# A change to a kernel

A Trainium2 kernel in Tile. Each change is traced through the code before it is run; then its result is given, and at the end why.

## The inputs

From the reference program:

~~~python
D_MODEL = 1024
BATCH = 1
SEQ = 256
DEPTH = 4
N_MIXERS = 3
D_FF = 2816
EPS = 1e-6
D_RNN = D_MODEL
RG_BLOCK = 128
RG_NBLOCKS = D_RNN // RG_BLOCK
RG_CONV = 4
RG_C = 8.0
FOX_HEADS = 16
FOX_HEAD_DIM = D_MODEL // FOX_HEADS
Q_BLOCK = 128
CV_KERNEL = 31
kernel_name = 'hybrid_rglru_fox_conformer_macaron'
~~~

The reference program's inputs, by name, type and shape:

~~~text
x: float32 [1, 256, 1024]
ffn_norm: float32 [4, 2, 1024]
ffn_w_in: float32 [4, 2, 1024, 5632]
ffn_w_out: float32 [4, 2, 2816, 1024]
mix_norm: float32 [4, 1024]
rg_w_in: float32 [2, 1024, 2048]
rg_conv_w: float32 [2, 4, 1024]
rg_conv_b: float32 [2, 1024]
rg_w_a: float32 [2, 8, 128, 128]
rg_b_a: float32 [2, 1024]
rg_w_x: float32 [2, 8, 128, 128]
rg_b_x: float32 [2, 1024]
rg_lambda: float32 [2, 1024]
rg_w_out: float32 [2, 1024, 1024]
fox_w_in: float32 [1, 1024, 3088]
fox_b_f: float32 [1, 16]
fox_q_norm: float32 [1, 64]
fox_k_norm: float32 [1, 64]
fox_w_out: float32 [1, 1024, 1024]
cv_w_in: float32 [1, 1024, 2048]
cv_b_in: float32 [1, 2048]
cv_dw_w: float32 [1, 31, 1024]
cv_dw_b: float32 [1, 1024]
cv_ln_g: float32 [1, 1024]
cv_ln_b: float32 [1, 1024]
cv_w_out: float32 [1, 1024, 1024]
cv_b_out: float32 [1, 1024]
~~~

## The kernel

This version passes the check below. Parts that the changes do not touch are left out, as marked.

~~~python
import numpy as np
import concourse.bass as bass
import concourse.tile as tile
from concourse import bacc as _bacc
from concourse import mybir
from concourse.bass_utils import run_bass_kernel_spmd as _run
from concourse.masks import make_identity
F32 = mybir.dt.float32
F32R = mybir.dt.float32r
I32 = mybir.dt.int32
AF = mybir.ActivationFunctionType
ALU = mybir.AluOpType
AX = mybir.AxisListType.X
PSUM = bass.MemoryType.PSUM
P = 128
D = 1024
KD = D // P
T = 256
TT = T // P
DEPTH = 4
FF = 2816
NF = FF // P
EPS = 1e-6
HEADS = 16
HD = 64
FPAD = 32
CK = 31
RK = 4
PADC = T + CK - 1
PADR = T + RK - 1
NEG = -1.0e30
SHARED = 3
CV_IN = (6, 7)
DVE_TAPS = [(0, 0, CK), (2, 0, CK), (5, 0, CK), (3, 15, 25)]
POOL_TAPS = [(1, 0, CK), (3, 0, 15), (4, 0, CK)]
PE_TAPS = [(3, 25, CK), (6, 0, CK), (7, 0, CK)]
MIXERS = [(i % 3, i // 3) for i in range(DEPTH)]
VEC = {}
# ... lines 39 to 50 left out
NVEC = _off
N_IN = DEPTH * 2 * NF + 2 * 8 + 12 + 8
N_OUT = DEPTH * 2 * NF + DEPTH * KD
class Feed:
    def __init__(self, nc, src, n, width, pool, raw_bufs, part_bufs, tag):
        self.nc, self.src, self.n, self.width = nc, src, n, width
        self.pool, self.raw_bufs, self.part_bufs, self.tag = pool, raw_bufs, part_bufs, tag
        self.raw, self.parts, self.plan, self.pieces = {}, {}, {}, {}
        self.nd = self.ns = self.nu = 0
    def load(self, upto):
        while self.nd < min(upto, self.n):
            t = self.pool.tile([P, self.width], F32, tag=self.tag + "r", bufs=self.raw_bufs,
                               name=f"{self.tag}r{self.nd}")
            for c in self.cuts(self.nd):
                self.nc.sync.dma_start(t[:, c], self.src[self.nd][:, c])
            self.raw[self.nd] = t
            self.nd += 1
    def cuts(self, i):
        n = self.pieces.get(i, 1)
        w = self.width // n
        return [slice(j * w, (j + 1) * w) for j in range(n)]
    def split_steps(self):
# ... lines 73 to 75 left out
        hi, lo = (self.pool.tile([P, self.width], F32R, tag=self.tag + x, bufs=self.part_bufs,
# ... lines 77 to 81 left out
        for c in self.cuts(i):
            if cast == "act":
                nc.scalar.activation(hi[:, c], raw[:, c], AF.Copy)
            else:
                nc.vector.tensor_copy(hi[:, c], raw[:, c])
            rest.tensor_tensor(lo[:, c], raw[:, c], hi[:, c].bitcast(F32), op=ALU.subtract)
            yield
    def split(self, upto):
        while self.ns < min(upto, self.n):
            for _ in self.split_steps():
                pass
    def take(self):
        self.split(self.nu + 1)
        r = self.parts.pop(self.nu)
        self.nu += 1
        return r
    def ahead(self, depth):
        self.split(self.nu + depth)
        self.load(self.ns + self.raw_bufs)
class Trunk:
    def __init__(self, nc, tc, ap, nsub):
        self.nc, self.tc, self.ap, self.nsub = nc, tc, ap, nsub
    def build(self, pools):
        nc = self.nc
        self.const, self.wpool, self.work, self.slab, self.psum = pools
        c = self.const
        self.fin = Feed(nc, self.ap["win"], N_IN, 2 * D, self.wpool, 2, 3, "wi")
        self.fout = Feed(nc, self.ap["wout"], N_OUT, D, self.wpool, 3, 3, "wo")
        self.x = [c.tile([P, 2, T], F32, name=f"x{b}") for b in range(4)]
        self.vec = c.tile([P, NVEC], F32, name="vec")
        nc.sync.dma_start(self.x[0], self.ap["xT"][:, 0:2, :])
        nc.sync.dma_start(self.vec, self.ap["vec"])
        self.fin.pieces[0] = 4
        self.fin.load(1)
        for b in range(1, 4):
            nc.sync.dma_start(self.x[b], self.ap["xT"][:, 2 * b:2 * b + 2, :])
        self.fin.load(2)
        self.fout.load(2)
        self.ident = c.tile([P, P], F32, name="ident")
        make_identity(nc, self.ident)
        self.ones = c.tile([P, P], F32, name="ones")
        nc.gpsimd.memset(self.ones, 1.0)
        self.seq = 0
        self.fin.plan[0] = ("dve", "dve")
        self.fin.pieces[1] = 2
        first = self.fin.split_steps()
        for b in range(4):
            self.prep_hi(b, 0, False)
            next(first)
            self.prep_lo(b, 0)
        for _ in first:
            pass
        self.fin.split(2)
        for b in range(4):
            self.prep_sq(b, 0)
        for s in range(self.nsub):
            l, part = divmod(s, 3)
            last = s == self.nsub - 1
            if part != 1:
                hook = None
                if s == 0:
                    hook = self.setup_lambda()
                elif s + 1 < self.nsub and part == 0 and MIXERS[l][0] == 2:
                    hook = self.conv_setup()
                self.ffn(s, last, hook, 1 if s == 0 else 6)
            else:
                kind, slot = MIXERS[l]
                for i in (2, 3):
                    self.fin.plan[self.fin.nu + i] = ("act", "pool")
                (self.rg, self.fox, self.conv)[kind](s, slot, last)
    def v(self, name, i=None):
        o, n = VEC[name]
        if i is None:
            return self.vec[:, o:o + n]
        return self.vec[:, o + i:o + i + 1]
    def prep_hi(self, b, s, sq=True):
        nc = self.nc
        if b == 0:
            self.xh, self.xl = ([self.work.tile([P, 2, T], F32R, tag=f"x{p}{i}", bufs=1,
                                                name=f"x{p}{s}_{i}") for i in range(4)]
                                for p in "hl")
            self.acc = self.work.tile([P, 2, T], F32, tag="acc", bufs=1, name=f"acc{s}")
        for j in range(2):
            nc.scalar.activation(self.xh[b][:, j], self.x[b][:, j], AF.Copy,
                                 scale=self.v(f"norm{s}", 2 * b + j))
        if sq:
            self.prep_sq(b, s)
    def prep_sq(self, b, s):
        nc = self.nc
        if b == 0:
            nc.scalar.activation(self.acc, self.x[b], AF.Square)
        else:
            sq = self.work.tile([P, 2, T], F32, tag="sq", bufs=2, name=f"sq{s}_{b}")
            nc.scalar.activation(sq, self.x[b], AF.Square)
            nc.gpsimd.tensor_tensor(self.acc, self.acc, sq, op=ALU.add)
    def prep_lo(self, b, s):
        for j in range(2):
            self.nc.vector.scalar_tensor_tensor(self.xl[b][:, j], self.x[b][:, j],
                                                self.v(f"norm{s}", 2 * b + j),
                                                self.xh[b][:, j].bitcast(F32),
                                                op0=ALU.mult, op1=ALU.subtract)
    def pr(self, shape=None):
        self.seq += 1
        return self.psum.tile(shape or [P, 2, T], F32, tag="pr", bufs=3, name=f"pr{self.seq}")
    def st(self, shape):
        self.seq += 1
        return self.psum.tile(shape, F32, tag="st", bufs=1, name=f"st{self.seq}")
    def tmp(self, shape, tag, bufs=1, dt=F32):
        self.seq += 1
        return self.work.tile(shape, dt, tag=tag, bufs=bufs, name=f"{tag}_{self.seq}")
    def rsqrt(self, z, shape, tag, iters=3):
        nc = self.nc
        y = self.tmp(shape, tag + "y")
        t = self.tmp([P, T], "sg", 2)[:, :shape[1]]
        nc.vector.tensor_scalar(y.bitcast(I32), z.bitcast(I32), -0.5, 1597463007.0,
                                op0=ALU.mult, op1=ALU.add)
        for _ in range(iters):
            nc.vector.tensor_tensor(t, z, y, op=ALU.mult)
            nc.vector.scalar_tensor_tensor(t, t, -0.5, y, op0=ALU.mult, op1=ALU.mult)
            nc.vector.scalar_tensor_tensor(y, t, 1.5, y, op0=ALU.add, op1=ALU.mult)
        return y
    def norm_stat(self):
        nc = self.nc
        ps = self.st([P, T])
        for j in range(2):
            nc.tensor.matmul(ps, self.ones, self.acc[:, j], start=(j == 0), stop=(j == 1))
        z = self.tmp([P, T], "h", 2)
        nc.vector.tensor_scalar(z, ps, 1.0 / D, EPS, op0=ALU.mult, op1=ALU.add)
        self.r_b = self.rsqrt(z, [P, T], "r")
    def bcast_cols(self, ps, cols):
        for i, col in enumerate(cols):
            self.nc.tensor.transpose(ps[:, i * P:(i + 1) * P], col.to_broadcast([P, P]), self.ident)
    def rb(self, n):
        return self.r_b[:, None, :].to_broadcast([P, n, T])
    def xk(self, k):
        return self.xh[k // 2][:, k % 2], self.xl[k // 2][:, k % 2]
    def in_steps(self, ps, ahead=2):
        nc = self.nc
        hi, lo = self.fin.take()
        hi = hi.rearrange("p (k j c) -> p k j c", k=KD, j=2)
        lo = lo.rearrange("p (k j c) -> p k j c", k=KD, j=2)
        for k in range(KD):
            xh, xl = self.xk(k)
            for j in range(2):
                for i, (w, m) in enumerate(((hi, xh), (hi, xl), (lo, xh))):
                    nc.tensor.matmul(ps[:, j], w[:, k, j], m,
                                     start=(k == 0 and j == 0 and i == 0),
                                     stop=(k == KD - 1 and i == 2), skip_group_check=True)
            yield
        self.fin.ahead(ahead)
    def in_unit(self, hook=None, at=2, ahead=2):
        ps = self.pr()
        for k, _ in enumerate(self.in_steps(ps, ahead)):
            if hook and k + 1 == at:
                hook()
        return ps
    def bank(self, b):
        self.seq += 1
        return self.psum.tile([P, 2, T], F32, tag=f"o{b}", bufs=1, name=f"o{b}_{self.seq}")
    def open_out(self):
        self.o = [self.bank(b) for b in range(4)]
    def out_mm(self, m, w, y, first, last):
        hi, lo = w
        yh, yl = y
        for i, (wt, mv) in enumerate(((hi, yh), (hi, yl), (lo, yh))):
            self.nc.tensor.matmul(self.o[m // 2][:, m % 2], wt[:, m * P:(m + 1) * P], mv,
                                  start=(first and m % 2 == 0 and i == 0), stop=(last and i == 2),
                                  skip_group_check=True)
    def out_steps(self, y, first, ahead=True):
        w = self.fout.take()
        for m in range(KD):
            self.out_mm(m, w, y, first, False)
            yield
        if ahead:
            self.fout.ahead(2)
    def out_unit(self, y, first, ahead=True):
        for _ in self.out_steps(y, first, ahead):
            pass
    def out_tail(self, ys, s, last, coef, bias=None):
        nc = self.nc
        ws = [self.fout.take() for _ in ys]
        for b in range(4):
            for i, y in enumerate(ys):
                for j in range(2):
                    self.out_mm(2 * b + j, ws[i], y, False, i == len(ys) - 1)
            if bias is None:
                nc.vector.scalar_tensor_tensor(self.x[b], self.o[b], coef, self.x[b],
                                               op0=ALU.mult, op1=ALU.add)
            else:
                for j in range(2):
                    nc.vector.scalar_tensor_tensor(self.x[b][:, j], self.o[b][:, j],
                                                   self.v(bias, 2 * b + j), self.x[b][:, j],
                                                   op0=ALU.add, op1=ALU.add)
            if last:
                nc.sync.dma_start(self.ap["out"][:, 2 * b:2 * b + 2, :], self.x[b])
            else:
                self.prep_hi(b, s + 1)
                if b:
# ... lines 280 to 282 left out
    def y_pair(self):
        self.seq += 1
        return (self.work.tile([P, T], F32R, tag="yh", bufs=4, name=f"yh{self.seq}"),
                self.work.tile([P, T], F32R, tag="yl", bufs=4, name=f"yl{self.seq}"))
    def ffn(self, s, last, hook=None, pace=0):
        nc = self.nc
        ps, ys = {}, {}
        def evac(p):
            gu = self.tmp([P, 2, T], "gu", 2)
            nc.vector.tensor_tensor(gu, ps.pop(p), self.rb(2), op=ALU.mult)
            sg = self.tmp([P, T], "sg", 2)
            nc.scalar.activation(sg, gu[:, 0], AF.Silu)
            h = self.tmp([P, T], "h", 2)
            nc.vector.tensor_tensor(h, sg, gu[:, 1], op=ALU.mult)
            yh, yl = ys[p] = self.y_pair()
            nc.scalar.activation(yh, h, AF.Copy)
            nc.vector.tensor_tensor(yl, h, yh.bitcast(F32), op=ALU.subtract)
        lag = 3
        for p in range(NF):
            ps[p] = self.in_unit(self.norm_stat if p == 1 else None, 1, 0 if p == 1 else 2)
            if p == 1:
                evac(0)
                self.fin.ahead(2)
                evac(1)
                self.fout.ahead(2)
            elif p > 1:
                if p == lag:
                    self.open_out()
                if p >= lag:
                    self.out_unit(ys.pop(p - lag), p == lag)
                evac(p)
            if p > 3 and hook:
                for _ in range(pace):
                    next(hook, None)
        for k in range(NF - lag, NF - 2):
            self.out_unit(ys.pop(k), False)
        self.out_tail([ys.pop(NF - 2), ys.pop(NF - 1)], s, last, 0.5)
    def log_sigmoid(self, z, n):
        nc = self.nc
        a, k, f, e, q, w = (self.tmp([P, TT * HEADS], "ls" + i)[:, :n] for i in "akfeqw")
        ki = self.tmp([P, TT * HEADS], "lsi", dt=I32)[:, :n]
        nc.vector.scalar_tensor_tensor(a, z, -1.0, z, op0=ALU.mult, op1=ALU.max)
        nc.vector.tensor_scalar(a, a, 86.0, None, op0=ALU.min)
# ... lines 326 to 329 left out
        nc.vector.tensor_scalar(ki, k, -8388608.0, 1065353216.0, op0=ALU.mult, op1=ALU.add)
        yield
        nc.scalar.activation(f, f, AF.Tanh, scale=0.5)
        yield
        nc.vector.tensor_scalar(e, f, 1.0, None, op0=ALU.add)
        nc.vector.reciprocal(e, e)
        nc.vector.tensor_scalar(f, f, -1.0, 1.0, op0=ALU.mult, op1=ALU.add)
        nc.vector.tensor_tensor(e, e, f, op=ALU.mult)
        nc.vector.tensor_tensor(e, e, ki.bitcast(F32), op=ALU.mult)
        yield
        nc.vector.tensor_scalar(w, e, 2.0, None, op0=ALU.add)
        nc.vector.reciprocal(w, w)
        nc.vector.tensor_tensor(w, e, w, op=ALU.mult)
        nc.vector.tensor_tensor(q, w, w, op=ALU.mult)
        nc.vector.tensor_scalar(f, q, 1.0 / 17.0, 1.0 / 15.0, op0=ALU.mult, op1=ALU.add)
        yield
        for d in (13.0, 11.0, 9.0, 7.0, 5.0, 3.0, 1.0):
            nc.vector.tensor_tensor(f, f, q, op=ALU.mult)
            nc.vector.tensor_scalar(f, f, 1.0 / d, None, op0=ALU.add)
            yield
        nc.vector.tensor_tensor(f, f, w, op=ALU.mult)
        nc.vector.tensor_scalar(z, z, 0.0, None, op0=ALU.min)
        nc.vector.scalar_tensor_tensor(z, f, -2.0, z, op0=ALU.mult, op1=ALU.add)
    def setup_lambda(self):
        nc = self.nc
        z = self.const.tile([P, 2 * KD], F32, name="lsl")
        nc.vector.tensor_copy(z, self.v("lam"))
        yield from self.log_sigmoid(z, 2 * KD)
        self.c2 = self.const.tile([P, 2 * KD], F32, name="c2")
        self.c4 = self.const.tile([P, 2 * KD], F32, name="c4")
# ... lines 360 to 362 left out
        for s in range(2):
            for nm, lst in (("rba", self.hba), ("rbx", self.hbx)):
                t = self.const.tile([P, KD], F32, name=f"h{nm}{s}")
                nc.vector.tensor_scalar(t, self.v(f"{nm}{s}"), 0.5, None, op0=ALU.mult)
                lst.append(t)
    def slabs(self, n):
        self.seq += 1
        return [self.slab.tile([P, KD * PADC], F32, tag=f"s{i}", bufs=1, name=f"s{i}_{self.seq}")
                for i in range(n)]
    def rg(self, s, slot, last):
        nc = self.nc
        S = self.slabs(6)
# ... lines 375 to 380 left out
        ps = {}
        def lift(j):
            nc.vector.tensor_tensor(up[:, 2 * j:2 * j + 2, RK - 1:], ps.pop(j), self.rb(2),
                                    op=ALU.mult)
        def taps(j):
            for k in range(RK):
                for n in (2 * j, 2 * j + 1):
                    wk = self.v(f"rcw{slot}", k * KD + n)
                    if k == 0:
                        nc.vector.tensor_scalar(uc[:, n], up[:, n, 0:T], wk,
                                                self.v(f"rcb{slot}", n),
                                                op0=ALU.mult, op1=ALU.add)
                    else:
                        nc.vector.scalar_tensor_tensor(uc[:, n], up[:, n, k:k + T], wk, uc[:, n],
                                                       op0=ALU.mult, op1=ALU.add)
        def gates(n):
            pg = self.bank(n % 4)
            for g in range(2):
                nc.tensor.matmul(pg[:, g], wg[:, g, n], uc[:, n], start=True, stop=True)
            nc.scalar.activation(tr[:, n], pg[:, 0], AF.Tanh, scale=0.5,
                                 bias=self.hba[slot][:, n:n + 1])
            nc.scalar.activation(ti[:, n], pg[:, 1], AF.Tanh, scale=0.5,
                                 bias=self.hbx[slot][:, n:n + 1])
        def decay(n):
            i = slot * KD + n
            c2, c4 = self.c2[:, i:i + 1], self.c4[:, i:i + 1]
            nc.scalar.activation(ee[:, n], tr[:, n], AF.Exp, scale=c2, bias=c2)
            nc.scalar.activation(tr[:, n], tr[:, n], AF.Tanh, scale=c4, bias=c4)
        def recip(g):
            n = slice(4 * g, 4 * g + 4)
            nc.vector.tensor_scalar(ee[:, n], ee[:, n], 0.5, 0.5, op0=ALU.mult, op1=ALU.add)
            m = b[:, n]
            nc.vector.scalar_tensor_tensor(m, tr[:, n], 1.0, ee[:, n],
                                           op0=ALU.subtract, op1=ALU.mult)
            nc.vector.scalar_tensor_tensor(ee[:, n], m, 2.0, ee[:, n], op0=ALU.add, op1=ALU.mult)
            nc.vector.scalar_tensor_tensor(uc[:, n], ti[:, n], 1.0, uc[:, n],
                                           op0=ALU.add, op1=ALU.mult)
            nc.gpsimd.tensor_tensor(uc[:, n], uc[:, n], ee[:, n], op=ALU.mult)
            nc.vector.tensor_scalar(ee[:, n], ee[:, n], 2.0, -1.0, op0=ALU.mult, op1=ALU.add)
        gt = v8(S[3])
        def evac_g(j):
            n = slice(2 * j, 2 * j + 2)
            nc.vector.tensor_tensor(gt[:, n], ps.pop(4 + j), self.rb(2), op=ALU.mult)
        def drive(n):
            nc.vector.tensor_tensor(b[:, n], tr[:, n], uc[:, n], op=ALU.mult)
            for i in range(n.start, n.stop):
                nc.vector.tensor_tensor_scan(ti[:, i], ee[:, i], b[:, i], 0.0,
                                             op0=ALU.mult, op1=ALU.add)
        lo4, hi4 = slice(0, 4), slice(4, 8)
        base = self.fin.nu
        for i in (4, 5, 7, 8, 9):
            self.fin.plan[base + i] = ("act", "pool")
        self.fin.plan[base + 6] = ("dve", "pool")
        for i in range(2):
            self.fout.plan[self.fout.nu + i] = ("act", "pool")
        ps[0] = self.in_unit()
        ps[1] = self.in_unit(self.norm_stat)
        lift(0)
        lift(1)
        taps(0)
        ps[2] = self.in_unit()
        taps(1)
        lift(2)
        taps(2)
        ps[3] = self.in_unit()
        lift(3)
        taps(3)
        for n in range(4):
            gates(n)
        for n in range(4):
            decay(n)
        ps[4] = self.in_unit()
        recip(0)
        for n in range(4, 8):
            gates(n)
        for n in range(4, 8):
            decay(n)
        ps[5] = self.in_unit()
        evac_g(0)
        recip(1)
        for n in (lo4, hi4):
            nc.scalar.activation(tr[:, n], tr[:, n], AF.Sqrt, scale=-1.0)
        self.fout.ahead(2)
        ps[6] = self.in_unit()
        evac_g(1)
        drive(lo4)
        nc.scalar.activation(gt[:, lo4], gt[:, lo4], AF.Gelu_apprx_tanh)
        ps[7] = self.in_unit()
        evac_g(2)
        ys = {}
# ... lines 471 to 475 left out
        def rest():
            drive(hi4)
            evac_g(3)
            nc.scalar.activation(gt[:, hi4], gt[:, hi4], AF.Gelu_apprx_tanh)
# ... lines 480 to 483 left out
        def a(n):
            if n < KD:
                first(n)
        def b(n):
            if n < KD:
                yh, _ = ys[n] = self.y_pair()
                cast(n, yh)
        def c(n):
            if n < KD:
                yh, yl = ys[n]
                src = rest(n)
                nc.vector.tensor_tensor(yl, src, yh.bitcast(F32), op=ALU.subtract)
# ... lines 496 to 514 left out
    def fox(self, s, slot, last):
        nc = self.nc
        S = self.slabs(6)
# ... lines 518 to 521 left out
        nbv = lambda h: nbt[(h % 8) // 4][:, (h % 4) * 3 * P:(h % 4 + 1) * 3 * P]
# ... lines 523 to 530 left out
        mask, tri = carve(12, 3 * P), carve(15, P)
# ... lines 532 to 543 left out
        rows = self.tmp([P, 2, T], "sq", 2)
# ... lines 545 to 550 left out
        def v_unit(c, hook=None):
# ... lines 552 to 554 left out
            for i in range(2):
                k = 2 * c + i
                xh, xl = self.xk(k)
                for tt in range(TT):
                    for hf in range(2):
                        dst = ob[2 * tt + hf].rearrange("p a b -> p (a b)")
                        for n, (a, w) in enumerate(((xh, hi), (xl, hi), (xh, lo))):
                            nc.tensor.matmul(dst, a[:, tt * P:(tt + 1) * P],
                                             w[:, i, hf * 512:(hf + 1) * 512],
                                             start=(k == 0 and n == 0),
                                             stop=(k == KD - 1 and n == 2))
                    if hook and i == 0 and tt == 0:
                        hook()
            self.fin.ahead(2)
        r_tok = self.tmp([P, TT], "rtok")
        r2 = self.tmp([P, TT], "r2")
        def token_rsqrt():
            ps = self.pr()
            for tt in range(TT):
                nc.tensor.transpose(ps[:, 0, tt * P:(tt + 1) * P], self.r_b[:, tt * P:(tt + 1) * P],
                                    self.ident)
            nc.vector.tensor_copy(r_tok, ps[:, 0, ::P])
            nc.vector.tensor_tensor(r2, r_tok, r_tok, op=ALU.mult)
        def forget_mm():
            ps = fps[0] = self.st([P, T])
            for k in range(KD):
                xh, xl = self.xk(k)
                for i, (w, m) in enumerate(((wfh, xh), (wfh, xl), (wfl, xh))):
                    nc.tensor.matmul(ps[:FPAD], w[:, k], m, start=(k == 0 and i == 0),
                                     stop=(k == KD - 1 and i == 2))
        def forget_turn():
            nc.vector.tensor_tensor(rows[:FPAD, 0], fps[0][:FPAD], self.r_b[:FPAD], op=ALU.mult)
            ps = self.st([P, TT, P])
            for tt in range(TT):
                nc.tensor.transpose(ps[:, tt], rows[:, 0, tt * P:(tt + 1) * P], self.ident)
            nc.vector.tensor_tensor(lg, ps[:, :, :HEADS],
                                    self.v("bf")[:, None, :].to_broadcast([P, TT, HEADS]),
                                    op=ALU.add)
            for _ in self.log_sigmoid(lg.rearrange("p a b -> p (a b)"), TT * HEADS):
                pass
        fps = {}
        cum = self.tmp([P, TT, HEADS], "cum")
        ncum = self.tmp([P, TT, HEADS], "ncum")
        def cumsum():
            ps = self.st([P, TT, HEADS])
            nc.tensor.matmul(ps[:, 0], tri, lg[:, 0], start=True, stop=True)
            nc.tensor.matmul(ps[:, 1], tri, lg[:, 1], start=True, stop=False)
            nc.tensor.matmul(ps[:, 1], self.ones, lg[:, 0], start=False, stop=True)
            nc.vector.tensor_copy(cum, ps)
            nc.vector.tensor_scalar(ncum, ps, -1.0, None, op0=ALU.mult)
        def bias_head(h, ps):
            self.bcast_cols(ps, [ncum[:, t, h:h + 1] for t in range(TT)])
            dst = nbv(h)
            nc.vector.scalar_tensor_tensor(dst[:, :P], ps[:, :P], cum[:, 0, h:h + 1], mask[:, :P],
                                           op0=ALU.add, op1=ALU.add)
            nc.vector.scalar_tensor_tensor(dst[:, P:], ps[:, :T], cum[:, 1, h:h + 1], mask[:, P:],
                                           op0=ALU.add, op1=ALU.add)
        sqs, stp, rqk = {}, {}, {}
        def qk_evac(b, ps):
            sq = sqs[b] = self.tmp([P, 2, T], "gu", 2)
            nc.scalar.activation(sq, ps, AF.Square)
            nc.scalar.activation(q[:, b], ps[:, 0], AF.Copy, scale=q8)
            nc.scalar.activation(kk[:, b], ps[:, 1], AF.Copy, scale=self.v("kg", 0))
        def qk_stat(b):
            if b % 4 == 0:
                stp[b // 4] = self.st([P, 2, T])
            nc.tensor.matmul(stp[b // 4][:FPAD], hsel[:, b % 4], sqs.pop(b),
                             start=(b % 4 == 0), stop=(b % 4 == 3))
        def qk_turn(g):
            nc.scalar.copy(rows[:FPAD], stp.pop(g)[:FPAD])
            ps = self.st([P, 2 * TT, P])
            for i in range(2 * TT):
                nc.tensor.transpose(ps[:, i], rows[:, i // TT, (i % TT) * P:(i % TT + 1) * P],
                                    self.ident)
            z = self.tmp([P, 2, TT, 8], "qz")
            nc.vector.tensor_tensor(z, ps[:, :, :8].rearrange("p (j t) h -> p j t h", j=2),
                                    r2[:, None, :, None].to_broadcast([P, 2, TT, 8]), op=ALU.mult)
            nc.vector.tensor_scalar(z, z, 1.0 / HD, EPS, op0=ALU.mult, op1=ALU.add)
            y = self.rsqrt(z.rearrange("p j t h -> p (j t h)"), [P, 32], "qk")
            r = rqk[g] = self.tmp([P, 2, TT, 8], "rqk", 2)
            nc.vector.tensor_tensor(r, y.rearrange("p (j t h) -> p j t h", j=2, t=TT),
                                    r_tok[:, None, :, None].to_broadcast([P, 2, TT, 8]),
                                    op=ALU.mult)
        def k_norm(g, banks):
            wides = []
            for i in range(4):
                wide = nbt[i % 2][:, 12 * P:14 * P] if i < 2 else sqw[i - 2]
                nc.vector.tensor_copy(
                    wide.rearrange("p (t h d) -> p t h d", t=TT, h=2),
                    rqk[g][:, 1, :, 2 * i:2 * i + 2, None].to_broadcast([P, TT, 2, HD]))
                wides.append(wide)
            for i in range(4):
                for tt in range(TT):
                    nc.tensor.transpose(banks[i][:, tt * P:(tt + 1) * P],
                                        wides[i][:, tt * P:(tt + 1) * P], self.ident)
                nc.vector.tensor_tensor(kk[:, 4 * g + i], kk[:, 4 * g + i], banks[i], op=ALU.mult)
        sqw = [nbt[i][:, 14 * P:16 * P] for i in range(2)]
        pb, pts, ops_, ys = {}, {}, {}, {}
        def flat(tag, w):
            if tag == "pr":
                return self.pr([P, w])
            self.seq += 1
            return self.psum.tile([P, w], F32, tag=tag, bufs=1, name=f"{tag}_{self.seq}")
        def scores(h, tag):
            b, hh = divmod(h, 2)
            rows = slice(hh * HD, (hh + 1) * HD)
            ps = flat(tag, 3 * P)
            nc.tensor.matmul(ps[:, :P], q[rows, b, :P], kk[rows, b, :P], start=True, stop=True)
            nc.tensor.matmul(ps[:, P:], q[rows, b, P:], kk[rows, b, :], start=True, stop=True)
            sc = scb[h % 2]
            nm, den, inv = (self.tmp([P, TT], t, 2) for t in ("nm", "den", "inv"))
            for tt, sl in ((0, slice(0, P)), (1, slice(P, 3 * P))):
                nc.vector.scalar_tensor_tensor(sc[:, sl], ps[:, sl],
                                               rqk[b // 4][:, 0, tt, h % 8:h % 8 + 1],
                                               nbv(h)[:, sl], op0=ALU.mult, op1=ALU.add)
                nc.vector.tensor_reduce(nm[:, tt:tt + 1], sc[:, sl], axis=AX, op=ALU.max,
                                        negate=True)
                nc.scalar.activation(sc[:, sl], sc[:, sl], AF.Exp, bias=nm[:, tt:tt + 1],
                                     accum_out=den[:, tt:tt + 1])
# ... lines 674 to 678 left out
        def turn(h, tag):
            ps = flat(tag, 3 * P)
            sc = pb.pop(h)
            for i in range(3):
                nc.tensor.transpose(ps[:, i * P:(i + 1) * P], sc[:, i * P:(i + 1) * P], self.ident)
            t = pts[h] = ptb[h % 2]
            nc.scalar.copy(t, ps)
        def pv(h, tag):
            b, hh = divmod(h, 2)
            rows = slice(hh * HD, (hh + 1) * HD)
            if hh == 0:
                ops_[b] = flat(tag, T)
            ps = ops_[b]
            t = pts.pop(h)
            nc.tensor.matmul(ps[rows, :], v_sb[:, 0, h * HD:(h + 1) * HD], t[:, :T],
                             start=True, stop=False, skip_group_check=True)
            nc.tensor.matmul(ps[rows, P:], v_sb[:, 1, h * HD:(h + 1) * HD], t[:, T:],
                             start=False, stop=True, skip_group_check=True)
            if hh == 1:
                ops_.pop(b)
                yh, yl = ys[b] = self.y_pair()
                nc.scalar.activation(yh, ps, AF.Copy)
                nc.vector.tensor_tensor(yl, ps, yh.bitcast(F32), op=ALU.subtract)
        base = self.fin.nu
        for i in (10, 11, 12, 13):
            self.fin.plan[base + i] = ("act", "pool")
        for i in range(KD):
            self.fout.plan[self.fout.nu + i] = ("act", "pool")
        v_unit(0)
        v_unit(1, self.norm_stat)
        forget_mm()
        v_unit(2)
        token_rsqrt()
        forget_turn()
        v_unit(3)
        for tt in range(TT):
            for hf in range(2):
                nc.scalar.activation(v_sb[:, tt, hf * 512:(hf + 1) * 512],
                                     ob[2 * tt + hf].rearrange("p a b -> p (a b)"), AF.Copy,
                                     scale=r_tok[:, tt:tt + 1])
        for b in range(6):
            ps = self.in_unit()
            qk_evac(b, ps)
            if b == 0:
                cumsum()
            else:
                qk_stat(b - 1)
            if 1 <= b <= 4:
                for h in (2 * b - 2, 2 * b - 1):
                    bias_head(h, flat(f"o{h % 2}", T))
            if b == 3:
                self.fout.ahead(2)
            if b == 4:
                qk_turn(0)
            if b == 5:
                k_norm(0, [flat(f"o{i}", T) for i in range(4)])
        def pump(gen, n):
            for _ in range(n):
                if next(gen, gen) is gen:
                    return
        def heads(h0, tags, gen, n, ahead):
            for i in range(10):
                if i < 8:
                    scores(h0 + i, tags[i % 2])
                pump(gen, n)
                if 1 <= i < 9:
                    turn(h0 + i - 1, tags[2])
                if ahead and i % 2 and i > 1:
                    two = self.pr()
                    for j in range(2):
                        bias_head(h0 + 8 + i - 3 + j, two[:, j])
                if i >= 2:
                    pv(h0 + i - 2, tags[3])
            for _ in gen:
                pass
        def late_qk():
            for b in (6, 7):
                ps = self.pr()
                yield from self.in_steps(ps)
                qk_evac(b, ps)
                qk_stat(b - 1)
            yield
            qk_stat(7)
            yield
            qk_turn(1)
        heads(0, ("o0", "o1", "o2", "o3"), late_qk(), 2, True)
        self.open_out()
        self.out_unit(ys.pop(0), True)
        k_norm(1, [self.pr([P, T]) for _ in range(2)] * 2)
        def early_out():
            for k in (1, 2, 3):
                yield from self.out_steps(ys.pop(k), False)
        heads(8, ("pr", "pr", "pr", "pr"), early_out(), 2, False)
        for k in range(4, 6):
            self.out_unit(ys.pop(k), False)
        self.out_tail([ys.pop(6), ys.pop(7)], s, last, 1.0)
    def conv_setup(self):
        self.cs = self.slabs(6)
        per = KD * PADC // P
        self.dg = {}
        for n, k0, k1 in PE_TAPS:
            for k in range(k0, k1):
                i, j = divmod(len(self.dg), per)
                t = self.dg[n, k] = self.cs[2 + i][:, j * P:(j + 1) * P]
                self.nc.gpsimd.tensor_tensor(t, self.ident,
                                             self.v("cdw", k * KD + n).to_broadcast([P, P]),
                                             op=ALU.mult)
                yield
        self.hp = self.cs[0].rearrange("p (n t) -> p n t", n=KD)
        self.nc.gpsimd.memset(self.hp[:, :, 0:CK - 1], 0.0)
    def conv(self, s, slot, last):
        nc = self.nc
        hp = self.hp
        cv = self.cs[1][:, :KD * T].rearrange("p (n t) -> p n t", n=KD)
        ps = {}
        def evac(n):
            t = self.tmp([P, 2, T], "gu", 2)
            nc.vector.tensor_tensor(t, ps.pop(n), self.rb(2), op=ALU.mult)
            sg = self.tmp([P, T], "sg", 2)
            nc.scalar.activation(sg, t[:, 1], AF.Sigmoid, bias=self.v("cbin", KD + n))
            nc.vector.scalar_tensor_tensor(hp[:, n, CK - 1:], t[:, 0], self.v("cbin", n), sg,
                                           op0=ALU.add, op1=ALU.mult)
        w = lambda n, k: self.v("cdw", k * KD + n)
        done, pend, pcs = {}, [], {}
        def dve_taps():
            left = [[n, k0, list(range(k0, k1))] for n, k0, k1 in DVE_TAPS]
            turn = 0
            while left:
                turn = 1 - turn if len(left) > 1 else 0
                n, k0, ks = left[turn]
                k = ks.pop(0)
# ... lines 810 to 815 left out
                if not ks:
                    left.pop(turn)
                yield n, not ks
        def pool_taps():
            for n, k0, k1 in POOL_TAPS:
                for k in range(k0, k1):
                    dst = cv[:, n] if k == k0 else self.tmp([P, T], "h", 2)
                    nc.scalar.activation(dst, hp[:, n, k:k + T], AF.Copy, scale=w(n, k))
                    if k > k0:
                        nc.gpsimd.tensor_tensor(cv[:, n], cv[:, n], dst, op=ALU.add)
                    yield n, k == k1 - 1
        def pe_taps():
            for n, k0, k1 in PE_TAPS:
                pc = pcs[n] = self.pr([P, T])
                for k in range(k0, k1):
                    nc.tensor.matmul(pc, self.dg[n, k], hp[:, n, k:k + T], start=(k == k0),
                                     stop=(k == k1 - 1))
                    yield n, k == k1 - 1
        gd, gp, ge = dve_taps(), pool_taps(), pe_taps()
        def run(gen, n):
            out, any_ = [], False
            for _ in range(n):
                r = next(gen, None)
                if r is None:
                    break
                any_ = True
                if r[1]:
                    out.append(r[0])
            return out if any_ else None
        todo, shared = [], [0]
        def note(got):
            for i, tiles in enumerate(got):
                for n in tiles or ():
                    if n != SHARED:
                        todo.append((n, pcs[n] if i == 1 else None))
                        continue
                    shared[0] += 1
                    if shared[0] == 3:
                        nc.vector.tensor_tensor(cv[:, n], cv[:, n], pcs[n], op=ALU.add)
                        todo.append((n, None))
        base = self.fin.nu
        for i in (8, 9):
            self.fin.plan[base + i] = ("act", "pool")
        self.fout.split(self.fout.nu + 2)
        ps[0] = self.in_unit()
        ps[1] = self.in_unit(self.norm_stat)
        evac(0)
        evac(1)
        for n in range(2, KD):
            ps[n] = self.in_unit(ahead=2 if n < 6 else 0)
            got = [run(gp, CV_IN[1]), None, run(gd, CV_IN[0] if n > 2 else 0)]
            evac(n)
            note(got)
        note([run(gp, 4), run(ge, 12), run(gd, 6)])
        cps = self.bank(1)[:, 0]
        nc.tensor.matmul(cps, self.ones, cv[:, 1], start=True, stop=True)
        cb = self.tmp([P, T], "rb")
        nc.scalar.mul(cb, cps, 1.0 / P)
        st = self.bank(2)
        nst = [0]
        def centre(n, src=None):
            src = cv[:, n] if src is None else src
            nc.vector.scalar_tensor_tensor(cv[:, n], src, self.v("cdb", n), cb,
                                           op0=ALU.add, op1=ALU.subtract)
            sq = self.tmp([P, T], "sg", 2)
            nc.scalar.activation(sq, cv[:, n], AF.Square)
            pend.append((cv[:, n], sq))
        def stats(keep):
            while len(pend) > keep:
                for i, t in enumerate(pend.pop(0)):
                    nc.tensor.matmul(st[:, i], self.ones, t, start=(nst[0] == 0 and i == 0),
                                     stop=(nst[0] == KD - 1), skip_group_check=True)
                nst[0] += 1
        while True:
            got = [run(gp, 4), run(ge, 6), run(gd, 6)]
            for n, src in todo:
# ... lines 892 to 898 left out
        m2, z, mr = (self.tmp([P, T], *t) for t in (("gu", 2), ("h", 2), ("rb",)))
        nc.scalar.activation(m2, st[:, 0], AF.Square)
        nc.vector.scalar_tensor_tensor(z, st[:, 1], float(D), m2, op0=ALU.mult, op1=ALU.subtract)
        nc.vector.tensor_scalar(z, z, 1.0 / D ** 2, EPS, op0=ALU.mult, op1=ALU.add)
        rs = self.rsqrt(z, [P, T], "r")
        nc.vector.scalar_tensor_tensor(mr, st[:, 0], 1.0 / D, rs, op0=ALU.mult, op1=ALU.mult)
        ys = {}
        def scale(n):
            eng = nc.gpsimd if n in (3, 5, 7) else nc.vector
            eng.tensor_tensor(cv[:, n], cv[:, n], rs, op=ALU.mult)
            eng.tensor_tensor(cv[:, n], cv[:, n], mr, op=ALU.subtract)
        def act(n, yh):
            nc.scalar.activation(cv[:, n], cv[:, n], AF.Silu, scale=self.v("clg", n),
                                 bias=self.v("clb", n))
            nc.scalar.activation(yh, cv[:, n], AF.Copy)
        self.finish((scale, act, lambda n: cv[:, n]), ys, s, last, 1.0, "cbo",
                    late={1: lambda: self.fin.ahead(1), 4: lambda: self.fin.ahead(2)})
def build(nsub=3 * DEPTH):
    nc = _bacc.Bacc("TRN2", target_bir_lowering=False, num_devices=1)
    ap = {}
    for name, shape in (("xT", [P, KD, T]), ("vec", [P, NVEC]), ("win", [N_IN, P, 2 * D]),
                        ("wout", [N_OUT, P, D]), ("wg", [2, P, 2, KD, P]), ("wf", [P, KD, FPAD])):
        ap[name] = nc.dram_tensor(name, shape, F32, kind="ExternalInput").ap()
    ap["out"] = nc.dram_tensor("out_0_dram", [P, KD, T], F32, kind="ExternalOutput").ap()
    with tile.TileContext(nc) as tc:
        with tc.manual_schedule():
            with tc.tile_pool(name="const", bufs=1) as const, \
                    tc.tile_pool(name="wpool", bufs=1) as wpool, \
                    tc.tile_pool(name="work", bufs=1) as work, \
                    tc.tile_pool(name="slab", bufs=1) as slab, \
                    tc.tile_pool(name="psum", bufs=1, space=PSUM) as psum:
                Trunk(nc, tc, ap, nsub).build((const, wpool, work, slab, psum))
    return nc
def _col(a):
    return a.reshape(-1, P).T
def pack(x, ffn_norm, ffn_w_in, ffn_w_out, mix_norm, rg_w_in, rg_conv_w, rg_conv_b, rg_w_a, rg_b_a,
# ... lines 935 to 940 left out
    def put(name, a):
        off, n = VEC[name]
        vec[:, off:off + n] = a
    def pairs(w, n):
        return w.reshape(KD, P, 2, n, P).transpose(3, 1, 0, 2, 4)
    for l in range(DEPTH):
        kind, slot = MIXERS[l]
# ... lines 948 to 978 left out
    put("qg", np.tile(fox_q_norm[0], 2)[:, None])
    put("kg", np.tile(fox_k_norm[0], 2)[:, None])
# ... lines 981 to 992 left out
def kernel(**inputs):
    inputs = {k: np.asarray(v) for k, v in inputs.items()}
    nc = build()
    r = _run(nc, [dict(zip(("xT", "vec", "win", "wout", "wg", "wf"), pack(**inputs)))], core_ids=[0])
    out = np.asarray(r.results[0]["out_0_dram"])
    return np.ascontiguousarray(out.transpose(2, 1, 0).reshape(1, T, D))
~~~

## The check

Each version is built for the chip and then run in the instruction-level simulator with its race detector on. The run must end, and the outputs must be finite and agree with the reference within bounds. A version can fail by a data race, a semaphore race, a deadlock, NaN or inf, wrong values, a read of memory that it has not written, or a refusal by the build. The simulator fills memory that was never written with NaN and refuses most reads of bytes that still belong to an earlier tile. Tile gives a tile its slot at its first write; tiles of one tag take their slots in the order in which the code first writes them, while other ready work may be reordered; a deadlock over slots is found when the kernel is built. The race detector takes semaphore waits and drains, with what follows from them, as order. Queue order serves between TensorE's matmuls and transposes, except in the row-tile case below; on another engine it does not order a compute instruction's write after an earlier compute instruction's read, whatever the distance. It also counts as data races, when nothing orders them, two engines on one PSUM bank and 32-partition quadrant, reads included; two matmuls from different row tiles of one tiling mode into one bank and quadrant; and two Pool instructions in which different Q7 cores both read or both write the same 16 partitions, the cores being counted from each operand's start partition. A wait on an engine's compute instruction covers its earlier compute instructions. Most reads of SBUF or PSUM bytes last written under another tensor's name are refused, padding included.

## Change 1, to the kernel above

~~~diff
--- before.py
+++ after.py
@@ -128,15 +128,16 @@
         for b in range(4):
             self.prep_hi(b, 0, False)
             next(first)
+            self.prep_sq(b, 0, True)
             self.prep_lo(b, 0)
         for _ in first:
             pass
         self.fin.split(2)
-        for b in range(4):
-            self.prep_sq(b, 0)
         for s in range(self.nsub):
             l, part = divmod(s, 3)
             last = s == self.nsub - 1
+            for i in (2, 3):
+                self.fin.plan[self.fin.nu + i] = ("act", "pool")
             if part != 1:
                 hook = None
                 if s == 0:
@@ -146,8 +147,6 @@
                 self.ffn(s, last, hook, 1 if s == 0 else 6)
             else:
                 kind, slot = MIXERS[l]
-                for i in (2, 3):
-                    self.fin.plan[self.fin.nu + i] = ("act", "pool")
                 (self.rg, self.fox, self.conv)[kind](s, slot, last)
     def v(self, name, i=None):
         o, n = VEC[name]
@@ -166,13 +165,16 @@
                                  scale=self.v(f"norm{s}", 2 * b + j))
         if sq:
             self.prep_sq(b, s)
-    def prep_sq(self, b, s):
-        nc = self.nc
-        if b == 0:
-            nc.scalar.activation(self.acc, self.x[b], AF.Square)
+    def prep_sq(self, b, s, pool=False):
+        nc = self.nc
+        sq = self.acc
+        if b:
+            sq = self.work.tile([P, 2, T], F32, tag="sq", bufs=2, name=f"sq{s}_{b}")
+        if pool:
+            nc.gpsimd.tensor_tensor(sq, self.x[b], self.x[b], op=ALU.mult)
         else:
-            sq = self.work.tile([P, 2, T], F32, tag="sq", bufs=2, name=f"sq{s}_{b}")
             nc.scalar.activation(sq, self.x[b], AF.Square)
+        if b:
             nc.gpsimd.tensor_tensor(self.acc, self.acc, sq, op=ALU.add)
     def prep_lo(self, b, s):
         for j in range(2):
@@ -208,6 +210,9 @@
         z = self.tmp([P, T], "h", 2)
         nc.vector.tensor_scalar(z, ps, 1.0 / D, EPS, op0=ALU.mult, op1=ALU.add)
         self.r_b = self.rsqrt(z, [P, T], "r")
+    def norm_start(self):
+        self.fin.ahead(2)
+        self.norm_stat()
     def bcast_cols(self, ps, cols):
         for i, col in enumerate(cols):
             self.nc.tensor.transpose(ps[:, i * P:(i + 1) * P], col.to_broadcast([P, P]), self.ident)
@@ -299,10 +304,9 @@
             nc.vector.tensor_tensor(yl, h, yh.bitcast(F32), op=ALU.subtract)
         lag = 3
         for p in range(NF):
-            ps[p] = self.in_unit(self.norm_stat if p == 1 else None, 1, 0 if p == 1 else 2)
+            ps[p] = self.in_unit(self.norm_start if p == 1 else None, 5 if s == 0 else 1)
             if p == 1:
                 evac(0)
-                self.fin.ahead(2)
                 evac(1)
                 self.fout.ahead(2)
             elif p > 1:
@@ -434,7 +438,7 @@
         for i in range(2):
             self.fout.plan[self.fout.nu + i] = ("act", "pool")
         ps[0] = self.in_unit()
-        ps[1] = self.in_unit(self.norm_stat)
+        ps[1] = self.in_unit(self.norm_start, 1)
         lift(0)
         lift(1)
         taps(0)
@@ -444,6 +448,7 @@
         taps(2)
         ps[3] = self.in_unit()
         lift(3)
+        self.fin.ahead(3)
         taps(3)
         for n in range(4):
             gates(n)
@@ -602,13 +607,15 @@
             nc.tensor.matmul(ps[:, 1], self.ones, lg[:, 0], start=False, stop=True)
             nc.vector.tensor_copy(cum, ps)
             nc.vector.tensor_scalar(ncum, ps, -1.0, None, op0=ALU.mult)
-        def bias_head(h, ps):
-            self.bcast_cols(ps, [ncum[:, t, h:h + 1] for t in range(TT)])
-            dst = nbv(h)
-            nc.vector.scalar_tensor_tensor(dst[:, :P], ps[:, :P], cum[:, 0, h:h + 1], mask[:, :P],
-                                           op0=ALU.add, op1=ALU.add)
-            nc.vector.scalar_tensor_tensor(dst[:, P:], ps[:, :T], cum[:, 1, h:h + 1], mask[:, P:],
-                                           op0=ALU.add, op1=ALU.add)
+        def bias_pair(h0, bank):
+            for j in range(2):
+                self.bcast_cols(bank[:, j], [ncum[:, t, h0 + j:h0 + j + 1] for t in range(TT)])
+            for j in range(2):
+                h, ps, dst = h0 + j, bank[:, j], nbv(h0 + j)
+                nc.vector.scalar_tensor_tensor(dst[:, :P], ps[:, :P], cum[:, 0, h:h + 1],
+                                               mask[:, :P], op0=ALU.add, op1=ALU.add)
+                nc.vector.scalar_tensor_tensor(dst[:, P:], ps[:, :T], cum[:, 1, h:h + 1],
+                                               mask[:, P:], op0=ALU.add, op1=ALU.add)
         sqs, stp, rqk = {}, {}, {}
         def qk_evac(b, ps):
             sq = sqs[b] = self.tmp([P, 2, T], "gu", 2)
@@ -620,9 +627,10 @@
                 stp[b // 4] = self.st([P, 2, T])
             nc.tensor.matmul(stp[b // 4][:FPAD], hsel[:, b % 4], sqs.pop(b),
                              start=(b % 4 == 0), stop=(b % 4 == 3))
-        def qk_turn(g):
+        def qk_rows(g):
             nc.scalar.copy(rows[:FPAD], stp.pop(g)[:FPAD])
-            ps = self.st([P, 2 * TT, P])
+        def qk_turn(g, ps):
+            ps = ps.rearrange("p j (t c) -> p (j t) c", t=TT)
             for i in range(2 * TT):
                 nc.tensor.transpose(ps[:, i], rows[:, i // TT, (i % TT) * P:(i % TT + 1) * P],
                                     self.ident)
@@ -724,13 +732,13 @@
             else:
                 qk_stat(b - 1)
             if 1 <= b <= 4:
-                for h in (2 * b - 2, 2 * b - 1):
-                    bias_head(h, flat(f"o{h % 2}", T))
+                bias_pair(2 * b - 2, self.bank(b % 2))
             if b == 3:
                 self.fout.ahead(2)
             if b == 4:
-                qk_turn(0)
+                qk_rows(0)
             if b == 5:
+                qk_turn(0, self.bank(2))
                 k_norm(0, [flat(f"o{i}", T) for i in range(4)])
         def pump(gen, n):
             for _ in range(n):
@@ -744,9 +752,7 @@
                 if 1 <= i < 9:
                     turn(h0 + i - 1, tags[2])
                 if ahead and i % 2 and i > 1:
-                    two = self.pr()
-                    for j in range(2):
-                        bias_head(h0 + 8 + i - 3 + j, two[:, j])
+                    bias_pair(h0 + 8 + i - 3, self.pr())
                 if i >= 2:
                     pv(h0 + i - 2, tags[3])
             for _ in gen:
@@ -757,10 +763,11 @@
                 yield from self.in_steps(ps)
                 qk_evac(b, ps)
                 qk_stat(b - 1)
-            yield
             qk_stat(7)
-            yield
-            qk_turn(1)
+            qk_rows(1)
+            for _ in range(4):
+                yield
+            qk_turn(1, self.st([P, 2, T]))
         heads(0, ("o0", "o1", "o2", "o3"), late_qk(), 2, True)
         self.open_out()
         self.out_unit(ys.pop(0), True)
@@ -858,7 +865,7 @@
             self.fin.plan[base + i] = ("act", "pool")
         self.fout.split(self.fout.nu + 2)
         ps[0] = self.in_unit()
-        ps[1] = self.in_unit(self.norm_stat)
+        ps[1] = self.in_unit(self.norm_start, 1)
         evac(0)
         evac(1)
         for n in range(2, KD):
~~~

### Trace

1. The hunks, in order.
   - Prologue: `prep_sq(b, 0, True)` moves into the per-`b` loop. It touches `acc`, tag `sq` (2 slots) and Pool.
   - `plan[nu+2]` and `plan[nu+3]` are now set for every sub-layer, not only for mixers.
   - `prep_sq` gains a Pool multiply variant.
   - New `norm_start` is `fin.ahead(2)` followed by `norm_stat`; tags `wir`, the `wi` parts (3 slots), `st`.
   - `ffn` uses it at p == 1, at step 5 for s == 0 and step 1 otherwise.
   - `rg` and `conv` use it in unit 1; `rg` adds `fin.ahead(3)` after unit 3.
   - `bias_head` becomes `bias_pair` on one whole bank: o1 or o0, later `pr`.
   - `qk_turn` splits into `qk_rows` and `qk_turn(g, ps)`, on o2 for g = 0 and a fresh `st` for g = 1. `late_qk` changes its yields.

2. Prologue squares. `prep_hi(0, 0, False)` creates `self.acc` before `prep_sq(0, 0, True)` runs `nc.gpsimd.tensor_tensor(sq, self.x[b], self.x[b], op=ALU.mult)` with `sq = self.acc`. All operands are fp32 SBUF, legal for Pool. For b = 1, 2, 3 a `sq` tile is written, then `acc += sq`. The tile for b = 3 takes the slot of b = 1, freed by an earlier Pool add.
   - Can different Q7 cores touch the same partitions? Every operand starts at partition 0 and spans 128, so core k keeps partitions 16k to 16k+15; the Trainium skill's GPSIMD page gives that mapping.
   - The ACT path writes `acc` for b = 0, and `sq` then the add otherwise, as formerly.

3. Plans. At s = 0, `fin.split(2)` has already run and nu = 0, so entries 2 and 3 become ("act", "pool"). Neither is split yet. For a mixer the assignment still precedes `base = self.fin.nu`, and rg's own entries start at base+4. Entries beyond `n` are unused keys. The body of `split_steps` is partly left out; the printed branches take "act", and `rest` does an all-SBUF subtract.

4. `norm_start` in the middle of a unit. Could the split need a part slot that the running unit holds?
   - s = 0: unit 0 takes index 0 and its closing `ahead(2)` has nu = 1, giving ns = 3 and raws 3 and 4 loaded.
   - Unit 1 takes index 1, so nu = 2. The hook splits index 3. Live parts are 1, 2, 3, exactly three.
   - Index 3 reuses the slot of index 0, whose matmuls were all issued in unit 0. ACT's `hi` therefore waits on finished-in-order PE work, not on unit 1.
   - `load(6)` puts raw 5 in raw 3's slot, released by the split just issued.
   - The unit's closing `ahead(2)` finds ns = 4 already and does nothing.
   - There is no wait on a later instruction, hence no slot cycle here. A middle ffn, rg and conv have the same counts relative to base. At the end `min(upto, self.n)` cuts them off.

5. `norm_stat` in the hook. At step 5 of s = 0, `k + 1 == at` is true at k = 4, so it runs exactly once, before `evac(0)` reads `r_b`. Its matmuls go to the `st` bank while the unit accumulates in `pr`, so no `start` clears the other's bits. `acc` is complete on Pool in program order before that read, and Tile supplies the wait.

6. `fin.ahead(3)` in rg. After unit 3, nu = base+4 and ns = base+6, with raws base+6 and base+7 loaded. The call splits base+6 into the part slot of base+3, whose unit has been issued. Live parts are base+4, 5, 6: three. `load(base+9)` puts raw base+8 where raw base+6 was. Unit 4 then adds nothing; unit 5 has nu = base+6 and splits base+7 into base+4's slot, already used up. The counts fit.

7. `bias_pair`. The bank tile is [P, 2, 256] fp32, 2048 bytes: one bank. Each `bank[:, j]` is [P, 256] and receives two 128-column transposes. Could a `start` damage the others? The flags clear bits, not data, and nothing accumulates here.
   - Could DVE read half 0 while PE writes half 1? All four transposes precede the reads, and Tile serializes two engines on one bank within a tensor.
   - b = 1 to 4 use o1, o0, o1, o0. The `ob` banks were read by the `v_sb` copies earlier, and b = 3 reuses o1 after b = 1's DVE reads. `ncum` comes from `cumsum` at b = 0.
   - In `heads`, i = 3, 5, 7, 9 give pairs 8, 10, 12, 14. Pair 14 overwrites heads 6 and 7, whose last scores were at i = 7.

8. `qk_rows(0)` and `qk_turn(0, ...)`. At b = 4, `qk_stat(3)` closes group 0 and ACT copies it into `rows`. At b = 5, `qk_stat(4)` opens `stp[1]` in `st`: is the old tile still needed? No, its sole reader was the copy at b = 4. `stp[1]` stays live afterwards, which rules out `st` for the turn; o2 is used instead.
   - The view "p j (t c) -> p (j t) c" has strides 256 and 128, so it merges to [P, 4, 128]; `ps[:, i]` is 128 columns.
   - `k_norm(0)` next writes a new o2 tile, after the `z` read frees the first. `rqk[0]` exists before `k_norm` and `scores`.
   - Partitions of `rows` beyond FPAD are initialised, if anywhere, in left-out lines 545 to 550; the same full-height transposes are in the passing kernel's `qk_turn`, so the diff adds no new bytes to read.

9. `late_qk` by count. Nexts 1 to 8 are unit 6; 9 to 16 are its tail and unit 7. Next 17 does `qk_evac(7)`, `qk_stat(6)`, `qk_stat(7)`, `qk_rows(1)` and the first yield; 18 to 20 are the other three. Ten pumps of two end there, and `for _ in gen` runs `qk_turn(1, self.st(...))`.
   - The new `st` tile follows the copy that freed `stp[1]`; `rows` is rewritten only after group 0's transposes.
   - The two live `gu` squares are those of blocks 6 and 7, matching bufs 2.
   - `k_norm(1)` comes after `heads`, so `rqk[1]` is set. `pr` still has ps6, ps7 and one pair at most; the pair at i = 5 follows the release of ps6 at i = 4.

10. Weighing. The riskiest new access is the mid-unit split into the third part slot; it closes with `r = self.parts.pop(self.nu)` one index ahead, leaving only the previous unit's slot to be reused. The second is o2 for `qk_turn(0)`, closed by its release before `k_norm`. Nothing found leads to a race, cycle or wrong value; the forecast is a pass, with the left-out lines as the remaining uncertainty.

Verdict before the run: it passes the check (chance of passing: 88 in 100).

### Result

The version passed the check.

## Why change 1 passed

A near version deadlocked:

~~~text
DeadlockException: Deadlock detected!
Tile st442_8249 (needed by I-8250, InstMatmult from kernel.py::635) is waiting for a slot of tag 'st' of pool 'psum' (bufs=1); all of that tag's slots are held by st441_8247.
Tile wir88_8452 (needed by I-8453, InstDMACopy from kernel.py::65) is waiting for a slot of tag 'wir' of pool 'wpool' (bufs=2); all of that tag's slots are held by wir86_8171, wir87_8241.
If the tiles on a line above must be live at the same time, raise bufs= for their tag or give some of them another tag.
  line 1002, in kernel: nc = build()
  line 930, in build: with tile.TileContext(nc) as tc:
~~~

From that version to this one:

~~~diff
--- before.py
+++ after.py
@@ -630,6 +630,6 @@
         def qk_rows(g):
             nc.scalar.copy(rows[:FPAD], stp.pop(g)[:FPAD])
-        def qk_turn(g):
-            ps = self.st([P, 2 * TT, P])
+        def qk_turn(g, ps):
+            ps = ps.rearrange("p j (t c) -> p (j t) c", t=TT)
             for i in range(2 * TT):
                 nc.tensor.transpose(ps[:, i], rows[:, i // TT, (i % TT) * P:(i % TT + 1) * P],
@@ -739,5 +739,5 @@
                 qk_rows(0)
             if b == 5:
-                qk_turn(0)
+                qk_turn(0, self.bank(2))
                 k_norm(0, [flat(f"o{i}", T) for i in range(4)])
         def pump(gen, n):
@@ -768,5 +768,5 @@
             for _ in range(4):
                 yield
-            qk_turn(1)
+            qk_turn(1, self.st([P, 2, T]))
         heads(0, ("o0", "o1", "o2", "o3"), late_qk(), 2, True)
         self.open_out()
~~~

The easiest place to break was the delayed turn of q/k group 0 in `fox`. `st` has `bufs=1`. At b = 4 `qk_stat(3)` closes `stp[0]` and `qk_rows(0)` copies it out. At b = 5 `qk_stat(4)` runs first; since 4 % 4 is 0 it takes the only `st` slot for `stp[1]`, which must live until `qk_rows(1)` in `late_qk`.

The near version then called `self.st([P, 2 * TT, P])` inside `qk_turn(0)`. The message has st442, wanted by a matmul at kernel.py::635, the transpose in `qk_turn`, waiting on st441. The consecutive name numbers fit only `qk_stat(4)` followed by `qk_turn(0)`; about `qk_turn(1)` many other names intervene. st441's last reader comes later in the code and needs later `qk_stat` matmuls, which `tc.manual_schedule()` keeps behind the waiting transpose on TensorE, so the slot can never free. The wir88 line is likely downstream, the weight splits stalling behind blocked TensorE work.

`qk_turn(0, self.bank(2))` uses tag o2 instead, and its tile is read into `z` before `k_norm(0)` asks for the next o2. `qk_turn(1, self.st([P, 2, T]))` is safe because `qk_rows(1)` has already read `stp[1]`. The kernel before the change was protected by calling `qk_turn(0)` at b = 4, ahead of `qk_stat(4)`. The rule, one slot per live tile of a tag, comes from the code's `bufs=1` and the message.

On a chip. No chip run of this version is shown, and a pass in the simulator leaves that open.

The trace in hindsight. The forecast was right. Step 8 decided it: `stp[1]` "stays live afterwards, which rules out `st` for the turn", which is what the near version's deadlock shows. Step 10 ranks the mid-unit weight split as riskiest and o2 second; the near run points to the choice of bank for `qk_turn(0)`, the second of these, though the split's count of three live parts recounts correctly. The ten pumps of two nexts each in step 9 also recount. Step 3 leaned on the partly left-out `split_steps`, and step 8 on left-out lines for the rows of `rows` beyond FPAD; the pass settles both in the simulator only.

To carry over. When a change delays a consumer that allocates from a `bufs=1` tag, list which tile of that tag is first written in between and whether its last reader still lies ahead.
